# A change to a kernel

A Trainium2 kernel in raw Bass. Each change is traced through the code before it is run; then its result is given, and at the end why.

## The inputs

From the reference program:

~~~python
D_MODEL = 1024
BATCH = 1
SEQ = 1024
DEPTH = 1
ATT_HEADS = 6
ATT_HEAD_DIM = 64
ATT_WIDTH = ATT_HEADS * ATT_HEAD_DIM
IDX_HEADS = 4
IDX_DIM = 64
TOPK_MAX = 256
QBLOCK = 32
POOL_GROUPS = 4
POOL_GROUP_DIM = 64
POOL_WIDTH = POOL_GROUPS * POOL_GROUP_DIM
POOL_WINDOWS = (2, 4, 8, 16)
GLA_HEADS = 4
GLA_DK = 48
GLA_DV = 96
GLA_KEY_WIDTH = GLA_HEADS * GLA_DK
GLA_VAL_WIDTH = GLA_HEADS * GLA_DV
GLA_GATE_RANK = 16
GLA_TAU = 16.0
GLA_CHUNK = 64
MIX_WIDTH = ATT_WIDTH + POOL_WIDTH + GLA_VAL_WIDTH
EPS = 1e-6
IN_SPLITS = (
    ATT_WIDTH, ATT_WIDTH, ATT_WIDTH, ATT_WIDTH,
    IDX_HEADS * IDX_DIM, IDX_DIM, IDX_HEADS,
    POOL_WIDTH, POOL_WIDTH,
    GLA_KEY_WIDTH, GLA_KEY_WIDTH, GLA_VAL_WIDTH,
    GLA_GATE_RANK, GLA_VAL_WIDTH,
)
IN_WIDTH = sum(IN_SPLITS)
kernel_name = "hybrid_dsa_pool_gla_parallel"
_drawn_inputs = setup_inputs
def setup_inputs(seed: int = 0) -> dict:
    key = jax.random.key(seed)
    ks = jax.random.split(key, 12)
    f32 = jnp.float32
    x = jax.random.normal(ks[0], (BATCH, SEQ, D_MODEL), f32)
    norm_g = 1.0 + 0.05 * jax.random.normal(ks[1], (DEPTH, D_MODEL), f32)
    w_in = jax.random.normal(ks[2], (DEPTH, D_MODEL, IN_WIDTH), f32) * D_MODEL ** -0.5
    att_q_gain = 1.0 + 0.05 * jax.random.normal(ks[3], (DEPTH, ATT_HEAD_DIM), f32)
    att_k_gain = 1.0 + 0.05 * jax.random.normal(ks[4], (DEPTH, ATT_HEAD_DIM), f32)
    pool_w = jax.random.normal(ks[5], (DEPTH, POOL_GROUPS, POOL_GROUP_DIM, POOL_GROUP_DIM), f32) * POOL_GROUP_DIM ** -0.5
    pool_scale = 1.0 + 0.1 * jax.random.normal(ks[6], (DEPTH, POOL_WIDTH), f32)
    gla_w_gate = jax.random.normal(ks[7], (DEPTH, GLA_GATE_RANK, GLA_KEY_WIDTH), f32) * GLA_GATE_RANK ** -0.5
    gla_b_gate = 0.1 * jax.random.normal(ks[8], (DEPTH, GLA_KEY_WIDTH), f32)
    gla_out_gain = 1.0 + 0.05 * jax.random.normal(ks[9], (DEPTH, GLA_DV), f32)
    w_out = jax.random.normal(ks[10], (DEPTH, MIX_WIDTH, D_MODEL), f32) * MIX_WIDTH ** -0.5
    return {"x": x, "norm_g": norm_g, "w_in": w_in, "att_q_gain": att_q_gain,
            "att_k_gain": att_k_gain, "pool_w": pool_w, "pool_scale": pool_scale,
            "gla_w_gate": gla_w_gate, "gla_b_gate": gla_b_gate,
            "gla_out_gain": gla_out_gain, "w_out": w_out}
def setup_inputs(seed=0):
    import zlib
    import numpy as np
    out = dict(_drawn_inputs(seed))
    spreads = {}
    factors = {'att_q_gain': 8.0,
     'att_k_gain': 8.0,
     'gla_b_gate': 3.658,
     'gla_out_gain': 3.138,
     'pool_scale': 3.318}
    for name, (base, spread) in spreads.items():
        noise = np.random.default_rng([zlib.crc32(name.encode()), seed]).standard_normal(out[name].shape)
        drawn = base * np.exp(spread * noise) if base else spread * noise
        out[name] = __import__('jax').numpy.asarray(drawn.astype(out[name].dtype))
    for name, factor in factors.items():
        out[name] = (out[name] * factor).astype(out[name].dtype)
    return out
~~~

## The kernel

This version passes the check below. Parts that the changes do not touch are left out, as marked.

~~~python
from contextlib import ExitStack
import numpy as np
import concourse.bass as bass
from concourse import mybir
F32 = mybir.dt.float32
F32R = mybir.dt.float32r
BF16 = mybir.dt.bfloat16
U32 = mybir.dt.uint32
I32 = mybir.dt.int32
U8 = mybir.dt.uint8
ALU = mybir.AluOpType
ACT = mybir.ActivationFunctionType
AX = mybir.AxisListType
P = 128
S = 1024
D = 1024
T = S // P
K = D // P
EPS = 1e-6
HEADS, HD = 6, 64
PAIRS = HEADS // 2
IH, IDIM = 4, 64
TOPK = 256
T0 = TOPK // P
TS = T - T0
GH, GK, GV, RANK = 4, 48, 96, 16
GP = 64
TAU = 16.0
CH = 64
WB = 384
NEG = -3.0e38
NEGM = -1.0e30
IDXW = IH * IDIM + IDIM + IH + RANK
C0 = IDXW
CW = 3 * WB
A0 = C0 + CW
AW = 4 * WB
B0 = A0 + AW
BW = 512
WCOLS = B0 + 2 * WB
BLOCK_AT = [0] + [C0 + WB * i for i in range(3)] + [A0 + WB * i for i in range(6)]
BLOCK_W = [IDXW] + [WB] * 8 + [BW - WB]
NBLK = len(BLOCK_W)
NC_UNITS = 3 * T
MOFF = [P * t * (t + 1) // 2 for t in range(T + 1)]
SOFF = [MOFF[t] - MOFF[T0] for t in range(T + 1)]
PADL = 16
CI, CC, CTI, CTS, CON, CCH, CNT, CW1 = 0, 128, 256, 384, 512, 640, 642, 674
CONSTS = 676
class Chain:
    def __init__(self, engine, sem, after_loop_wait=None):
        self.engine, self.sem, self.n, self.off = engine, sem, 0, 0
        self.after_loop_wait = after_loop_wait
    def step(self, ins):
        ins.then_inc(self.sem, 1)
        self.n += 1
    def wait(self):
        self.engine.wait_ge(self.sem, self.off + self.n)
        if self.after_loop_wait and not isinstance(self.off, int):
            self.after_loop_wait(self.engine)
    def link(self, ins):
        self.step(ins)
        self.wait()
    def loop(self, i, stride):
        self.off, self.began, self.stride = i * stride, self.n, stride
    def end(self, rounds):
        assert self.n - self.began == self.stride, (self.n - self.began, self.stride)
        self.off = 0
        self.n += self.stride * (rounds - 1)
def program(nc, d):
    ctx = ExitStack()
    with ctx:
        def sb(name, shape, dt=F32):
            return ctx.enter_context(nc.sbuf_tensor(name, shape, dt))
        def sem(name):
            return ctx.enter_context(nc.semaphore(name))
        const = sb("const", [P, CONSTS])
        ident = const[:, CI:CI + P]
        causal = const[:, CC:CC + P]
        tri_upto = const[:, CTI:CTI + P]
        tri_after = const[:, CTS:CTS + P]
        ones = const[:, CON:CON + P]
        in_chunk = const[:, CCH:CCH + 2]
        pool_cnt = const[:, CNT:CNT + 32].rearrange("p (m t) -> p m t", m=2)
        pool_w1 = const[:, CW1:CW1 + 2]
        norm_g = sb("norm_g", [P, K])
        mask = sb("mask", [P, MOFF[T]], BF16)
        iw = sb("iw", [P, T, IH])
        gg = sb("gg", [P, T, RANK])
        ssx = sb("ssx", [P, T])
        rstd = sb("rstd", [P, T])
        rtmp = sb("rtmp", [P, 32])
        neghalf = sb("neghalf", [P, 32])
        qgain = sb("qgain", [P, HD])
        kgain = sb("kgain", [P, HD])
        gain_o = sb("gain_o", [P, GV])
        wg = sb("wg", [RANK + 1, GH * GK])
        pscale = sb("pscale", [P, 2])
        cnt = sb("cnt", [P, TS])
        pat = sb("pat", [P, TS], U32)
        cand = sb("cand", [P, TS], U32)
        inc = sb("inc", [P, TS], U32)
        bit = sb("bit", [P, TS], U32)
        need = sb("need", [P, TS])
        gss = sb("gss", [P, GH])
        grs = sb("grs", [P, GH])
        gdec = sb("gdec", [P, 4])
        dec = sb("dec", [P, 2, 4])
        mx = sb("mx", [P, 3])
        nmx = sb("nmx", [P, 3])
        rsum = sb("rsum", [P, PAIRS, T, 2])
        rinv = sb("rinv", [P, PAIRS, T, 2])
        ssq = sb("ssq", [P, 32])
        rqk = sb("rqk", [P, 32])
        kib = 1024
        placed = {}
        def place(items):
            with ExitStack() as layer:
                at = 0
                for name, shape, dt, first in sorted(items, key=lambda x: x[3]):
                    assert first >= at, (name, first, at)
                    if first > at:
                        layer.enter_context(nc.sbuf_tensor(f"gap_{name}", [P, first - at], U8))
                    placed[name] = layer.enter_context(nc.sbuf_tensor(name, shape, dt))
                    size = int(np.prod(shape[1:])) * {F32: 4, F32R: 4, BF16: 2, U8: 1}[dt]
                    at = first + (size + 31) // 32 * 32
                    placed.setdefault("top", 0)
                    placed["top"] = max(placed["top"], at)
        SC, RL, EV, GL = 124 * kib, 141 * kib, 150 * kib, 156 * kib
        place([("hT_hi", [P, K, S], F32R, 0), ("hT_lo", [P, K, S], F32R, 32 * kib),
               ("w_hi", [P, 2, K, WB], F32R, 64 * kib), ("w_lo", [P, 2, K, WB], F32R, 88 * kib),
               ("w_raw", [P, K, WB], F32, 112 * kib),
               ("scores", [P, SOFF[T]], F32, SC), ("relus", [P, 2, S], F32, RL),
               ("evac", [P, 4, WB], F32, EV),
               ("stage", [P, 2, 6, P], F32, GL), ("iqT", [P, IH, TS * P], F32R, GL + 6 * kib),
               ("ikT", [P, 2, S], F32R, GL + 18 * kib)])
        g = GL
        gla = []
        for name, shape, dt in (
                ("gin", [P, 2, CW], F32), ("ggs", [P, RANK], F32), ("ggT", [RANK + 1, P], F32), ("nl", [P, GH, GP], F32),
                ("sp_a", [P, GH, GK], F32), ("sp_r", [P, GH, GK], F32), ("eb", [P, GH, GK], F32),
                ("enb", [P, GH, GK], F32), ("ed", [P, GH, GK], F32), ("qs", [P, GH, GP], F32),
                ("ks", [P, GH, GP], F32), ("kd", [P, GH, GP], F32), ("qkT", [P, 2, 4, P], F32),
                ("kv", [P, 2, 2, 2, GV], F32), ("state", [P, 5, 2, GV], F32),
                ("att", [P, GH, P], F32), ("osb", [P, 2, GH, GV], F32), ("osq", [P, GH, GV], F32),
                ("yT", [P, 3, P], F32)):
            gla.append((name, shape, dt, g))
            g += int(np.prod(shape[1:])) * 4
        place(gla)
        place([("xT_raw", [P, 4, S], F32, SC), ("x_ring", [P, 2, D], F32, RL)])
        place([("uT", [P, 2, PADL + S], F32, SC), ("zT", [P, 2, S], F32, SC + 8320),
               ("win", [P, 2, PADL + S], F32, RL)])
        place([("rdiag", [P, T, P], F32, RL), ("rstdB", [P, S], F32, EV), ("wpd", [P, 2, P], F32, EV + 4 * kib)])
        place([("wo_hi", [P, K, 512], F32R, 0), ("wo_lo", [P, K, 512], F32R, 16 * kib),
               ("wo_raw", [P, 4, 512], F32, 32 * kib), ("mixA", [P, PAIRS, S], F32, 40 * kib),
               ("kT", [P, 2, 2, S], F32R, 56 * kib), ("v", [P, T, PAIRS * P], F32, 72 * kib),
               ("qT", [P, 2, S], F32R, 88 * kib), ("prob", [P, 3, S], F32, 96 * kib),
               ("oT_a", [P, S], F32, 108 * kib), ("gate", [P, T, PAIRS * P], F32, 112 * kib),
               ("mix_raw", [P, K - PAIRS, S], F32, 124 * kib), ("oT_b", [P, S], F32, 144 * kib),
               ("probT", [P, 2, T, P], F32, 148 * kib),
               ("raw_qk", [P, 2, T, P], F32, GL), ("sq", [P, 2, T, P], F32, GL + 8 * kib),
               ("qk_st", [P, 2, 2, T, P], F32, GL + 16 * kib)])
        place([("mix_hi", [P, K, S], F32R, 52 * kib), ("mix_lo", [P, K, S], F32R, 84 * kib),
               ("res", [P, 4, 512], F32, 116 * kib), ("outb", [P, 4, 512], F32, 148 * kib),
               ("wo_hi2", [P, K, 512], F32R, GL), ("wo_lo2", [P, K, 512], F32R, GL + 16 * kib)])
        v_ = placed
        hT_hi, hT_lo, w_hi, w_lo, w_raw = (v_[n] for n in ("hT_hi", "hT_lo", "w_hi", "w_lo", "w_raw"))
        scores, relus, evac, stage, iqT, ikT = (v_[n] for n in ("scores", "relus", "evac", "stage", "iqT", "ikT"))
        (gin, ggs, ggT, nl, sp_a, sp_r, eb, enb, ed, qs, ks, kd, qkT, kv, state, att, osb, osq, yT) = (
            v_[n[0]] for n in gla)
        xT_raw, x_ring, uT, zT, win, rdiag, rstdB, wpd = (
            v_[n] for n in ("xT_raw", "x_ring", "uT", "zT", "win", "rdiag", "rstdB", "wpd"))
        (wo_hi, wo_lo, wo_raw, mixA, qT, kT, prob, probT, v, gate, raw_qk, sq, qk_st, mix_hi, mix_lo, res,
         outb, mix_raw, wo_hi2, wo_lo2) = (v_[n] for n in (
             "wo_hi", "wo_lo", "wo_raw", "mixA", "qT", "kT", "prob", "probT", "v", "gate", "raw_qk", "sq",
# ... lines 176 to 179 left out
        whole = ctx.enter_context(nc.sbuf_tensor("region", [P, v_["top"]], U8))
        del whole
        pA = ctx.enter_context(nc.psum_tensor("pA", [P, 2, 512], F32))
        pB = ctx.enter_context(nc.psum_tensor("pB", [P, 2, 512], F32))
        p4, p5, p6, p7 = (ctx.enter_context(nc.psum_tensor(f"p{i}", [P, 512], F32)) for i in range(4, 8))
        bank = [pA[:, 0, :], pA[:, 1, :], pB[:, 0, :], pB[:, 1, :], p4[:, :], p5[:, :], p6[:, :], p7[:, :]]
        proj_c = nc.dram_tensor("proj_c", [S, CW], F32).ap()
        proj_a = nc.dram_tensor("proj_a", [S, AW], F32).ap()
        pool_d = nc.dram_tensor("pool_d", [2, P, S], F32).ap()
        gla_d = nc.dram_tensor("gla_d", [3, P, P + S], F32).ap()
# ... lines 190 to 201 left out
        dve_done, act_done, pool_done = sem("dve_done"), sem("act_done"), sem("pool_done")
        gin_in = [sem(f"gin_in{i}") for i in range(2)]
        ggs_ready = sem("ggs_ready")
        ggT_made, z_made, sums_made, qkT_made, att_made, o_made, y_turned = (
            sem(n) for n in ("ggT_made", "z_made", "sums_made", "qkT_made", "att_made", "o_made", "y_turned"))
# ... lines 207 to 232 left out
        SMALL = 8 * 16
        NU = NC_UNITS + 4 * T
        NDOT = TS * IH
        NBK = NU // 4 * 16
        OUT_ORDER = [3, 4, 5, 6, 7, 0, 1, 2]
        OUT_TILES = [0, 1, 2, 3, 6, 4, 5, 7]
        YB_BANK = [1, 3, 6, 7]
        def flat(ap):
            return ap.rearrange("p a n -> p (a n)")
        def tiles(t0, n=1):
            return slice(t0 * P, (t0 + n) * P)
        def idx_kept_after(t):
            return t + 1 if t < T0 else T0 + 2 * (t + 1 - T0)
        def groups(t):
            return [range(a, min(a + 4, t + 1)) for a in range(0, t + 1, 4)]
        STEPS = HEADS * T
        QK_ROUND = 10
# ... lines 250 to 269 left out
        def wait_kept(engine, no):
            engine.wait_ge(kept_act if by_act[no] else kept_dve, sum(a == by_act[no] for a in by_act[:no + 1]))
        def group_bank(no):
            return bank[(4, 5, 7)[no % 3]]
        def last_prob_group(s):
            return max(no for (step, _), no in prob_group.items() if step == s)
        def alone(engine):
            engine.sem_inc(passed, 1)
        @block.sync
        def _(sp):
            def load_w(n_at, width, k):
                return sp.dma_start(w_raw[:, k, 0:width], d["w"][k * P:(k + 1) * P, n_at:n_at + width])
# ... lines 282 to 307 left out
            for i in range(4):
                sp.wait_ge(spilled[i], NC_UNITS // 4 * 16)
            with sp.Fori(0, 2) as it:
                for b in range(2):
                    blk = it * 2 + b
                    for j in range(2):
                        sp.wait_ge(y_done, it * 4 + (2 * b + j) + 1)
                        sp.dma_start(gin[:, j, :], proj_c[bass.ds((blk * 2 + j) * P, P), :]).then_inc(gin_in[j], 16)
                    for t in range(T):
                        sp.wait_ge(proj_kept, it * 16 + (NC_UNITS + 8 * b + t + 1))
                        sp.dma_start(proj_a[tiles(t), bass.ds(blk * WB, WB)], evac[:, t % 4, :]).then_inc(spilled[t % 4], 16)
                        sp.wait_ge(w_ready, it * 16 + (K * (5 + b) + t + 1))
                        sp.dma_start(w_raw[:, t, :], d["w"][t * P:(t + 1) * P, bass.ds(blk * WB + (A0 + 2 * WB), WB)]).then_inc(w_in[t], 16)
                        if t in (0, 7):
                            j = t // 7
                            sp.wait_ge(y_kept, it * 4 + (2 * b + j + 2))
                            alone(sp)
                            sp.dma_start(gla_d[:, :, bass.ds((blk * 2 + j) * P, P)].rearrange("c p n -> p c n"),
# ... lines 326 to 337 left out
            def load_qk(p):
                for w in range(2):
                    sp.dma_start(raw_qk[:, w, :, :], proj_a[:, w * WB + p * P:w * WB + p * P + P].rearrange("(t p) n -> p t n", p=P)).then_inc(qk_in, 16)
# ... lines 341 to 345 left out
            def load_wo(n):
                k, half = n % K, n // K
                if n >= 4:
                    sp.wait_ge(wo_ready, n - 3)
                sp.dma_start(wo_raw[:, n % 4, :], d["w_out"][OUT_ORDER[k] * P:(OUT_ORDER[k] + 1) * P,
                                                            512 * half:512 * half + 512]).then_inc(wo_in[n % 4], 16)
            def swap(h):
                for half in range(2):
                    wait_kept(sp, head_group[h, 1 + 2 * half])
                    cols = slice(512 * half, 512 * half + 512)
                    for a, b in ((0, HD), (HD, 0)):
                        sp.dma_start(kT[a:a + HD, h % 2, 1, cols].bitcast(F32), kT[b:b + HD, h % 2, 0, cols].bitcast(F32)).then_inc(swapped[half], 16)
# ... lines 358 to 382 left out
            def out_at(u):
                return (tiles(OUT_TILES[u]), slice(0, 512)) if u < T else (tiles(u - T), slice(512, 1024))
# ... lines 385 to 394 left out
        def _(pe):
            def project(out, t, buf, width, first_k=0, last_k=K, ready=None):
                for k in range(first_k, last_k):
                    if ready is not None:
                        pe.wait_ge(w_ready, ready + k + 1)
                    for n, (a, w) in enumerate(((hT_hi, w_hi), (hT_hi, w_lo), (hT_lo, w_hi))):
                        last = nc.tensor.matmul(out, a[:, k, tiles(t)], w[:, buf, k, 0:width],
                                                start=(k == 0 and n == 0), stop=(k == K - 1 and n == 2))
                return last
# ... lines 404 to 421 left out
            def dots(n):
                t, h = T0 + n // IH, n % IH
                width = (t + 1) * P
                if n >= 2:
                    pe.wait_ge(dots_relu, n - 1)
                dst = (pA, pB)[n % 2]
                for c in range(0, width, 512):
                    w = min(512, width - c)
                    for m in range(2):
                        last = nc.tensor.matmul(dst[:, c // 512, 0:w], iqT[:, h, (t - T0) * P:(t - T0 + 1) * P],
                                                ikT[:, m, c:c + w], start=(m == 0), stop=(m == 1))
                last.then_inc(dots_made, 1)
# ... lines 434 to 443 left out
            pe.wait_ge(gla_clear, 1)
            def gla(stage_no, i, j, rounds):
                if stage_no == 1:
                    if j == 0:
# ... lines 448 to 450 left out
                if stage_no == 2:
                    pe.wait_ge(ggT_kept, i + 1)
                    nc.tensor.matmul(bank[1][:, 0:GH * GK], ggT[:, :], wg[:, :], start=True, stop=True).then_inc(z_made, 1)
                if stage_no == 3:
                    pe.wait_ge(nl_done, i + 1)
# ... lines 456 to 463 left out
                if stage_no == 4:
# ... lines 465 to 471 left out
                    for c in range(2):
                        rows = slice(CH * c, CH * c + CH)
                        for h in range(GH):
                            p, hh = h // 2, h % 2
                            last = nc.tensor.matmul(bank[6 + c][GP * hh:GP * hh + GP, GV * p:GV * p + GV], kd[rows, h, :],
                                                    gin[rows, j, WB + GV * h:WB + GV * h + GV], start=True, stop=True)
                    last.then_inc(qkT_made, 1)
                if stage_no == 5:
# ... lines 480 to 488 left out
                if stage_no == 6:
# ... lines 490 to 493 left out
                    for h in (0, 2, 1, 3):
                        p, hh = h // 2, h % 2
                        rows = slice(GP * hh, GP * hh + GK)
                        cols = slice(GV * p, GV * p + GV)
                        o_bank = bank[3 * (1 + hh)]
                        nc.tensor.matmul(o_bank[:, cols], att[:, h, :], gin[:, j, WB + GV * h:WB + GV * h + GV],
                                         start=True, stop=False, skip_group_check=True)
                        for c in range(2):
# ... lines 502 to 504 left out
                if stage_no == 7:
# ... lines 506 to 508 left out
                    last.then_inc(y_turned, 1)
            with pe.Fori(0, 2) as it:
                for b in range(2):
                    for t in range(T):
                        pe.wait_ge(proj_kept, it * 16 + (NC_UNITS + 8 * b + t - 1))
                        project(bank[4 + t % 2][:, 0:WB], t, b, WB, ready=it * 16 + K * (4 + b) if t == 0 else None).then_inc(proj_made, 1)
                        if t == 0:
                            gla(7, it * 4 + (2 * b - 1), 1, None)
                        if t < 6:
                            gla(t + 1, it * 4 + 2 * b, 0, it * 2 + b)
                        if 0 < t < 7:
                            gla(t, it * 4 + (2 * b + 1), 1, it * 2 + b)
                        if t == 7:
                            gla(7, it * 4 + 2 * b, 0, None)
            for u in range(8):
                m, half = u // 2, u % 2
                if u == 1:
                    gla(7, T - 1, 1, None)
                    pe.wait_ge(rdiag_ready, 1)
                    pe.wait_ge(y_kept, T + 1)
# ... lines 529 to 613 left out
            def out(t, k, w_hi_, w_lo_):
                for n, (a, w) in enumerate(((mix_hi, w_hi_), (mix_hi, w_lo_), (mix_lo, w_hi_))):
                    last = nc.tensor.matmul(bank[t], a[:, k, tiles(t)], w[:, k, :],
                                            start=(k == 0 and n == 0), stop=(k == K - 1 and n == 2))
                return last
# ... lines 619 to 644 left out
        def _(act):
            own = Chain(act, act_done)
            for t in range(T):
                act.wait_ge(x_in[t % 2], 16 * (t // 2 + 1))
                nc.scalar.activation(x_ring[:, t % 2, :], x_ring[:, t % 2, :], ACT.Square,
                                     accum_out=ssx[:, t:t + 1]).then_inc(x_squared, 1)
            for s, n in ((y_kept, 1), (y_out, 16)):
                act.sem_inc(s, n)
            for t in range(T):
                act.wait_ge(idx_turned, t + 1)
                if t >= T0:
                    nc.scalar.activation(iqT[:, :, (t - T0) * P:(t - T0 + 1) * P],
                                         bank[t].rearrange("p (h n) -> p h n", h=IH), ACT.Copy).then_inc(idx_kept, 1)
                nc.scalar.activation(ikT[:, :, tiles(t)],
                                     bank[t if t < T0 else t - T0][:, 0:2 * P].rearrange("p (m n) -> p m n", m=2),
                                     ACT.Copy).then_inc(idx_kept, 1)
            def relu(n):
                t = T0 + n // IH
                act.wait_ge(dots_made, n + 1)
                if n >= 2:
                    act.wait_ge(dots_added, n - 1)
                src = flat((pA, pB)[n % 2][:, :, :])
                nc.scalar.activation(relus[:, n % 2, 0:(t + 1) * P], src[:, 0:(t + 1) * P], ACT.Relu).then_inc(dots_relu, 1)
            def keep(u_off, u, t, func, spills):
                act.wait_ge(proj_made, u_off + (u + 1))
                if spills is not None:
                    act.wait_ge(spilled[u % 4], spills)
                nc.scalar.activation(evac[:, u % 4, :], bank[4 + u % 2][:, 0:WB], func,
                                     scale=rstd[:, t:t + 1]).then_inc(proj_kept, 1)
            for n in range(1, 4):
                for t in range(T):
                    u = (n - 1) * T + t
                    if n == 1 and t < TS:
                        for h in range(IH):
                            relu(t * IH + h)
                    keep(0, u, t, ACT.Silu if n == 3 else ACT.Copy, 16 * (u // 4) if u >= 4 else None)
            act.wait_ge(gla_clear, 1)
            def turn_in(i, tile_at):
                nc.scalar.activation(ggs[:, :], gg[:, bass.ds(tile_at, 1), :].rearrange("p a n -> p (a n)"), ACT.Copy).then_inc(ggs_ready, 1)
            def gla(stage_no, i, j):
                if stage_no == 1:
                    act.wait_ge(ggT_made, i + 1)
                    nc.scalar.activation(ggT[0:RANK, :], bank[0][0:RANK, 0:P], ACT.Copy).then_inc(ggT_kept, 1)
                if stage_no == 2:
                    act.wait_ge(z_made, i + 1)
                    z = bank[1][:, 0:GH * GK].rearrange("p (h n) -> p h n", h=GH)
                    nc.scalar.activation(sp_r[:, :, :], z, ACT.Relu, scale=-1.0)
                    own.link(nc.scalar.activation(sp_a[:, :, :], z, ACT.Abs))
                    own.link(nc.scalar.activation(sp_a[:, :, :], sp_a[:, :, :], ACT.Exp, scale=-1.0))
                    nc.scalar.activation(sp_a[:, :, :], sp_a[:, :, :], ACT.Ln, bias=1.0).then_inc(sp_kept, 1)
                if stage_no == 3:
                    act.wait_ge(sums_made, i + 1)
                    upto = bank[2][:, 0:256].rearrange("p (h n) -> p h n", h=GH)[:, :, 0:GK]
                    after = bank[2][:, 256:512].rearrange("p (h n) -> p h n", h=GH)[:, :, 0:GK]
                    nc.scalar.activation(eb[:, :, :], upto, ACT.Exp, scale=-1.0 / TAU)
                    nc.scalar.activation(enb[:, :, :], upto, ACT.Exp, scale=1.0 / TAU)
                    nc.scalar.activation(ed[:, :, :], after, ACT.Exp, scale=-1.0 / TAU)
                    nc.scalar.activation(gdec[:, :], bank[0][:, 0:4], ACT.Exp, scale=-1.0 / TAU).then_inc(exps_kept, 1)
                if stage_no == 4:
                    act.wait_ge(qkT_made, i + 1)
                    src = bank[3].rearrange("p (a n) -> p a n", a=4)
                    nc.scalar.activation(qkT[:, j, 0:2, :], src[:, 0:2, :], ACT.Copy, scale=float(GK) ** -0.5)
                    nc.scalar.activation(qkT[:, j, 2:4, :], src[:, 2:4, :], ACT.Copy).then_inc(qkT_kept, 1)
                    for c in range(2):
                        last = nc.scalar.activation(flat(kv[:, j, c, :, :]), bank[6 + c][:, 0:2 * GV], ACT.Copy)
                    last.then_inc(kv_kept, 1)
                if stage_no == 5:
                    act.wait_ge(att_made, i + 1)
                    for hh in range(2):
                        dst = att[:, :, :].rearrange("p (a b) n -> p b a n", b=2)[:, hh]
                        src = bank[2 - hh][:, 0:2 * P].rearrange("p (a n) -> p a n", a=2)
                        for c in range(2):
                            r = slice(CH * c, CH * c + CH)
                            last = nc.scalar.activation(dst[r, :, r], src[r, :, r], ACT.Copy)
                    last.then_inc(att_kept, 1)
                if stage_no == 6:
                    act.wait_ge(o_made, i + 1)
                    for h in range(GH):
                        nc.scalar.activation(osq[:, h, :], bank[3 * (1 + h % 2)][:, GV * (h // 2):GV * (h // 2) + GV], ACT.Square,
                                             accum_out=gss[:, h:h + 1])
                    for hh in range(2):
                        last = nc.scalar.activation(osb[:, j, :, :].rearrange("p (a b) n -> p b a n", b=2)[:, hh],
                                                    bank[3 * (1 + hh)][:, 0:2 * GV].rearrange("p (a n) -> p a n", a=2), ACT.Copy)
                    last.then_inc(o_kept, 1)
                if stage_no == 7:
                    act.wait_ge(y_turned, i + 2)
                    act.wait_ge(y_out, i * 16 + 32)
                    nc.scalar.activation(flat(yT[:, :, :]), bank[3 * j][:, 0:3 * P], ACT.Copy).then_inc(y_kept, 1)
            with act.Fori(0, 2) as it:
                own.loop(it, 2 * 2 * 2)
                for b in range(2):
                    for t in range(T):
                        if t < 2:
                            if t == 1:
                                act.wait_ge(ggT_made, it * 4 + (2 * b + 1))
                            turn_in(None, it * 4 + (2 * b + t))
                        act_u = NC_UNITS + 8 * b + t
                        keep(it * 16, act_u, t, ACT.Copy, it * 64 + 16 * (act_u // 4))
                        if t == 0:
                            gla(7, it * 4 + (2 * b - 1), 1)
                        if t < 6:
                            gla(t + 1, it * 4 + 2 * b, 0)
                        if 0 < t < 7:
                            gla(t, it * 4 + (2 * b + 1), 1)
                        if t == 7:
                            gla(7, it * 4 + 2 * b, 0)
                own.end(2)
            gla(7, T - 1, 1)
            for i in range(4):
                act.wait_ge(spilled[i], NBK)
            act.wait_ge(rstdB_made, 1)
            nc.scalar.activation(rstdB[:, :], flat(pA[:, :, :]), ACT.Copy).then_inc(rstdB_ready, 1)
            def squares(p):
                act.wait_ge(qk_in, p * 32 + 32)
                for w in range(2):
                    last = nc.scalar.activation(flat(sq[:, w, :, :]), flat(raw_qk[:, w, :, :]), ACT.Square)
                last.then_inc(qk_squared, 1)
            def mix_high(k):
                c = OUT_ORDER[k]
                if c >= PAIRS:
                    act.wait_ge(mix_in, 16 * (K - PAIRS))
                if k == 1:
                    act.wait_ge(pv_made, STEPS)
                if c < PAIRS:
                    act.wait_ge(mixA_done, c + 1)
                src = mix_raw[:, k, :] if c >= PAIRS else mixA[:, c, :]
                nc.scalar.activation(mix_hi[:, k, :], src, ACT.Copy).then_inc(mixhi_ready, 1)
            squares(0)
            for u in range(4, 8):
                act.wait_ge(pf_kept, u + 1)
                z = zT[:, (u - 4) // 2, 512 * (u % 2):512 * (u % 2) + 512]
                nc.scalar.activation(z, z, ACT.Silu).then_inc(silu_done, 1)
                if u == 4:
                    act.wait_ge(qk_split, 2)
                    squares(1)
            def keep_groups(i):
                for no, kind, what in plan[i + 1]:
                    if by_act[no]:
                        act.wait_ge(turned, no + 1)
                        if kind == "head":
                            (h, n) = what
                            dst = (kT[:, h % 2, 0, :] if n % 2 else qT[:, h % 2, :])[:, 512 * (n // 2):512 * (n // 2) + 512]
                        else:
                            s, grp = what
                            dst = flat(probT[:, s % 2, grp[0]:grp[-1] + 1, :])
                            if s >= 2:
                                act.wait_ge(pv_made, s - 1)
                        nc.scalar.activation(dst, group_bank(no)[:, 0:dst.shape[-1]], ACT.Copy).then_inc(kept_act, 1)
            keep_groups(-1)
            act.wait_ge(z_in, 16)
            nc.scalar.activation(flat(gate[:, :, :]), flat(gate[:, :, :]), ACT.Silu).then_inc(gate_silu, 1)
            for i in range(STEPS + 4):
# ... lines 797 to 804 left out
                if i < STEPS:
                    h, t = i // T, i % T
                    act.wait_ge(max_ready, i + 1)
                    nc.scalar.activation(prob[:, i % 3, 0:(t + 1) * P], prob[:, i % 3, 0:(t + 1) * P], ACT.Exp,
                                         bias=nmx[:, i % 3:i % 3 + 1], accum_out=rsum[:, h // 2, t, h % 2:h % 2 + 1]).then_inc(prob_done, 1)
                if i < STEPS + 3:
                    keep_groups(i)
# ... lines 812 to 819 left out
        def _(dve):
# ... lines 821 to 845 left out
            for n in range(NDOT):
# ... lines 847 to 852 left out
                else:
                    dve.wait_ge(dots_added, n)
                    vec.scalar_tensor_tensor(out=sc, in0=relus[:, n % 2, 0:(t + 1) * P], scalar=wgt, in1=sc,
                                             op0=ALU.mult, op1=ALU.add).then_inc(dots_added, 1)
                if h == IH - 1:
                    dve.wait_ge(dots_added, n + 1)
                    diag = scores[:, SOFF[t] + t * P:SOFF[t + 1]]
                    own.step(vec.tensor_tensor(diag, diag, causal, ALU.add))
            own.wait()
            def count(thresholds, op, dst):
                for t in range(T0, T):
                    at = thresholds if isinstance(thresholds, float) else thresholds[:, t - T0:t - T0 + 1]
                    last = vec.tensor_scalar(out=seen[:, SOFF[t]:SOFF[t + 1]], in0=scores[:, SOFF[t]:SOFF[t + 1]], scalar1=at,
                                             scalar2=None, op0=op, op1=ALU.add, accum_out=dst[:, t - T0:t - T0 + 1])
                link(last)
            link(vec.memset(bit[:, :], 1 << 30))
# ... lines 869 to 880 left out
            count(thr, ALU.is_gt, cnt)
            link(vec.tensor_scalar(need[:, :], cnt[:, :], -1.0, float(TOPK), ALU.mult, ALU.add))
            for t in range(T0, T):
                sc, m = scores[:, SOFF[t]:SOFF[t + 1]], mask[:, MOFF[t]:MOFF[t + 1]]
                width, at = (t + 1) * P, slice(t - T0, t - T0 + 1)
                eq, upto = relus[:, 0, 0:width], relus[:, 1, 0:width]
                link(vec.tensor_scalar(eq, sc, thr[:, at], None, ALU.is_equal))
                link(vec.tensor_tensor_scan(out=upto, data0=eq, data1=eq, initial=0.0, op0=ALU.add, op1=ALU.max))
                link(vec.scalar_tensor_tensor(out=eq, in0=upto, scalar=need[:, at], in1=eq, op0=ALU.is_le, op1=ALU.mult))
                link(vec.scalar_tensor_tensor(out=upto, in0=sc, scalar=thr[:, at], in1=eq, op0=ALU.is_gt, op1=ALU.add))
                link(vec.tensor_scalar(m, upto, -NEGM, NEGM, ALU.mult, ALU.add))
            link(vec.memset(mask[:, MOFF[1]:MOFF[1] + P], 0.0))
            for t in range(T0):
# ... lines 894 to 902 left out
            def keep(u):
                dve.wait_ge(pf_made, u + 1)
                m, half = u // 2, u % 2
                cols = slice(512 * half, 512 * half + 512)
                dst = uT[:, m, PADL + 512 * half:PADL + 512 * half + 512] if m < 2 else zT[:, m - 2, cols]
                vec.tensor_tensor(dst, bank[4 + u % 2], rstdB[:, cols], ALU.mult).then_inc(pf_kept, 1)
            def add_shifted(dst, src, shift, rows):
                link(vec.tensor_tensor(dst[rows, shift:PADL + S], src[rows, shift:PADL + S], src[rows, 0:PADL + S - shift], ALU.add))
            def pool(m):
                dve.wait_ge(pf_kept, 2 * m + 2)
# ... lines 913 to 928 left out
            def sums(p):
                dve.wait_ge(qk_squared, p + 1)
                vec.tensor_reduce(ssq[:, :], sq[:, :, :, :].rearrange("p w t (h n) -> p (w t h) n", h=2), axis=AX.X,
                                  op=ALU.add).then_inc(qk_summed, 1)
            keep(0)
            sums(0)
# ... lines 935 to 973 left out
            def mix_low(k):
                c = OUT_ORDER[k]
                dve.wait_ge(mixhi_ready, k + 1)
                src = mix_raw[:, k, :] if c >= PAIRS else mixA[:, c, :]
                vec.tensor_tensor(mix_lo[:, k, :], src, mix_hi[:, k, :].bitcast(F32), ALU.subtract).then_inc(mixlo_ready, 1)
            g_all = gate[:, :, :].rearrange("p t (h n) -> p t h n", n=HD)
            for i in range(STEPS + 4):
                if i < STEPS:
# ... lines 982 to 986 left out
                    vec.tensor_tensor_reduce(out=prob[:, i % 3, 0:width], in0=flat((pA, pB)[i % 2][:, :, :])[:, 0:width],
                                             in1=mask[:, MOFF[t]:MOFF[t + 1]], scale=1.0, scalar=NEG, op0=ALU.add, op1=ALU.max,
                                             accum_out=mx[:, i % 3:i % 3 + 1]).then_inc(logits_read, 1)
                    dve.wait_ge(logits_read, i + 1)
                    vec.tensor_scalar(nmx[:, i % 3:i % 3 + 1], mx[:, i % 3:i % 3 + 1], -1.0, None, ALU.mult).then_inc(max_ready, 1)
# ... lines 992 to 1005 left out
            for u in range(2 * T):
                dve.wait_ge(out_made, u + 1)
                dve.wait_ge(res_in[u % 4], 16 * (u // 4 + 1))
                if u >= 4:
                    dve.wait_ge(out_out[u % 4], 16 * (u // 4))
                vec.tensor_tensor(outb[:, u % 4, :], bank[OUT_TILES[u] if u < T else u - T], res[:, u % 4, :], ALU.add).then_inc(out_added, 1)
        @block.gpsimd
        def _(pool):
            own = Chain(pool, pool_done, alone)
            link = own.link
            gp = nc.gpsimd
            def split_w(buf, k, width, arrived):
                pool.wait_ge(w_in[k], arrived)
                if not isinstance(arrived, int):
                    alone(pool)
                link(gp.tensor_scalar(w_hi[:, buf, k, 0:width], w_raw[:, k, 0:width], 1.0, 1.0, ALU.mult, ALU.mult))
                gp.tensor_tensor(w_lo[:, buf, k, 0:width], w_raw[:, k, 0:width], w_hi[:, buf, k, 0:width].bitcast(F32),
                                 ALU.subtract).then_inc(w_ready, 1)
            own.step(gp.memset(neghalf[:, :], -0.5))
            for n in range(5):
                if n == 2:
                    pool.wait_ge(x_squared, T)
                    link(gp.tensor_scalar(rtmp[:, 0:T], ssx[:, :], 1.0 / D, EPS, ALU.mult, ALU.add))
                    gp.tensor_tensor(rstd[:, :], rtmp[:, 0:T], neghalf[:, 0:T], ALU.pow).then_inc(rstd_ready, 1)
                    pool.wait_ge(idx_made, T)
                if n > 2:
                    pool.wait_ge(proj_made, T * (n - 2))
                for k in range(K):
                    split_w(n % 2, k, BLOCK_W[n], 16 * (n + 1))
            pool.wait_ge(dots_made, NDOT)
            for buf, val in ((nl, 0.0), (qs, 0.0), (ks, 0.0), (kd, 0.0), (att, 0.0)):
                gp.memset(buf[:, :, :], val)
            gp.memset(osb[:, 1, :, :], 0.0)
            gp.memset(state[:, 4, :, :], 0.0)
            link(gp.memset(ggT[:, :], 1.0))
            pool.sem_inc(gla_clear, 1)
            def gla(stage_no, i, j, rounds):
                if stage_no == 2:
                    pool.wait_ge(sp_kept, i + 1)
                    gp.tensor_tensor(nl[:, :, 0:GK], sp_a[:, :, :], sp_r[:, :, :], ALU.add).then_inc(nl_done, 1)
                if stage_no == 3:
                    pool.wait_ge(exps_kept, i + 1)
                    pool.wait_ge(gin_in[j], rounds * 16 + 16)
                    q = gin[:, j, 0:GH * GK].rearrange("p (h n) -> p h n", h=GH)
                    k = gin[:, j, GH * GK:2 * GH * GK].rearrange("p (h n) -> p h n", h=GH)
                    gp.tensor_tensor(qs[:, :, 0:GK], q, eb[:, :, :], ALU.mult)
                    gp.tensor_tensor(ks[:, :, 0:GK], k, enb[:, :, :], ALU.mult)
                    gp.tensor_tensor(kd[:, :, 0:GK], k, ed[:, :, :], ALU.mult)
                    gp.tensor_scalar(dec[:, j, :], gdec[:, :], 1.0, 1.0, ALU.mult, ALU.mult).then_inc(scaled_done, 1)
                if stage_no == 4:
                    pool.wait_ge(kv_kept, i + 1)
                    pool.wait_ge(scaled_done, i + 1)
                    alone(pool)
                    if j == 0:
                        link(gp.tensor_scalar(flat(state[:, 0, :, :]), flat(state[:, 4, :, :]), 1.0, 1.0, ALU.mult, ALU.mult))
                    for c in range(2):
                        n = 2 * j + c
                        for p in range(2):
                            own.step(gp.tensor_scalar(state[:, n + 1, p, :], state[:, n, p, :], dec[:, j, 2 * p + c:2 * p + c + 1], 1.0, ALU.mult, ALU.mult))
                        own.wait()
                        own.step(gp.tensor_tensor(flat(state[:, n + 1, :, :]), flat(state[:, n + 1, :, :]), flat(kv[:, j, c, :, :]), ALU.add))
                        own.wait()
                    pool.sem_inc(state_done, 1)
                if stage_no == 5:
                    pool.wait_ge(att_kept, i + 1)
                    alone(pool)
                    gp.affine_select(out=att[:, :, :], in_=att[:, :, :], compare_op=ALU.is_ge, fill=0.0, base=0,
                                     pattern=[[0, GH], [1, P]], channel_multiplier=-1).then_inc(masked_done, 1)
                if stage_no == 6:
                    pool.wait_ge(o_kept, i + 1)
                    alone(pool)
                    link(gp.tensor_scalar(grs[:, :], gss[:, :], 1.0 / GV, EPS, ALU.mult, ALU.add))
                    link(gp.tensor_tensor(grs[:, :], grs[:, :], neghalf[:, 0:GH], ALU.pow))
                    link(gp.tensor_tensor(osb[:, j, :, :], osb[:, j, :, :], grs[:, :, None].broadcast_to([P, GH, GV]), ALU.mult))
                    link(gp.tensor_tensor(osb[:, j, :, :], osb[:, j, :, :], gain_o[:, None, :].broadcast_to([P, GH, GV]), ALU.mult))
                    z = gin[:, j, 2 * WB:3 * WB]
                    gp.tensor_tensor(flat(osb[:, j, :, :]), flat(osb[:, j, :, :]), z, ALU.mult).then_inc(y_done, 1)
            with pool.Fori(0, 2) as it:
                own.loop(it, 2 * (K + 1 + 2 * 6 + 2 * 4))
                for b in range(2):
                    pool.wait_ge(proj_made, it * 16 + T * (3 + b))
                    for t in range(T):
                        split_w((b + 1) % 2, t, WB, it * 32 + 16 * (6 + b))
                        if t < 7:
                            gla(t + 1, it * 4 + 2 * b, 0, it * 2 + b)
                        if t > 0:
                            gla(t, it * 4 + (2 * b + 1), 1, it * 2 + b)
                own.end(2)
            for i in range(4):
                pool.wait_ge(spilled[i], NBK)
            link(gp.memset(wpd[:, :, :], 0.0))
            pool.sem_inc(wpd_clear, 1)
            pool.wait_ge(proj_made, T * 7)
            for k in range(K):
                split_w(1, k, BLOCK_W[9], 16 * 10)
            def norm_qk(p):
                pool.wait_ge(qk_in, p * 32 + 32)
                pool.wait_ge(qk_summed, p + 1)
                link(gp.tensor_scalar(rtmp[:, :], ssq[:, :], 1.0 / HD, EPS, ALU.mult, ALU.add))
                link(gp.tensor_tensor(rqk[:, :], rtmp[:, :], neghalf[:, :], ALU.pow))
                link(gp.tensor_scalar(rqk[:, 0:2 * T], rqk[:, 0:2 * T], HD ** -0.5, 1.0, ALU.mult, ALU.mult))
                for w in range(2):
                    raw = raw_qk[:, w, :, :].rearrange("p t (h n) -> p (t h) n", h=2)
                    nrm = sq[:, w, :, :].rearrange("p t (h n) -> p (t h) n", h=2)
                    link(gp.tensor_tensor(nrm, raw, rqk[:, 2 * T * w:2 * T * w + 2 * T, None].broadcast_to([P, 2 * T, HD]), ALU.mult))
                    own.step(gp.tensor_tensor(nrm, nrm, (qgain, kgain)[w][:, None, :].broadcast_to([P, 2 * T, HD]), ALU.mult))
                own.wait()
                pool.sem_inc(qk_normed, 1)
            def split_qk(h):
                if h >= 2:
                    pool.wait_ge(turned, head_group[h - 2, 3] + 1)
                for w in range(2):
                    st = qk_st[:, w, h % 2, :, :]
                    src = sq[:, w, :, HD * (h % 2):HD * (h % 2) + HD]
                    link(gp.tensor_scalar(st[:, :, 0:HD].bitcast(F32R), src, 1.0, 1.0, ALU.mult, ALU.mult))
                    last = gp.tensor_tensor(st[:, :, HD:P], src, st[:, :, 0:HD], ALU.subtract)
                last.then_inc(qk_split, 1)
            def split_wo(n, hi, lo):
                pool.wait_ge(wo_in[n % 4], 16 * (n // 4 + 1))
                k = n % K
                link(gp.tensor_scalar(hi[:, k, :], wo_raw[:, n % 4, :], 1.0, 1.0, ALU.mult, ALU.mult))
                gp.tensor_tensor(lo[:, k, :], wo_raw[:, n % 4, :], hi[:, k, :].bitcast(F32), ALU.subtract).then_inc(wo_ready, 1)
            norm_qk(0)
            split_qk(0)
            split_qk(1)
            norm_qk(1)
            split_qk(2)
            for n in range(4):
                split_wo(n, wo_hi, wo_lo)
            split_qk(3)
            norm_qk(2)
            split_qk(4)
            for n in range(4, K):
                split_wo(n, wo_hi, wo_lo)
            split_qk(5)
            pool.wait_ge(turned, head_group[HEADS - 1, 3] + 1)
            for n in range(K, 2 * K):
                split_wo(n, wo_hi2, wo_lo2)
def kernel(x, norm_g, w_in, att_q_gain, att_k_gain, pool_w, pool_scale, gla_w_gate, gla_b_gate,
           gla_out_gain, w_out):
    import concourse.bacc as bacc
    from concourse.bass_utils import run_bass_kernel_spmd as run
    def cols(a, b):
        return np.asarray(w_in)[0][:, a:b]
    def rows(a, n):
        return np.ascontiguousarray(np.broadcast_to(np.asarray(a).reshape(1, n), (P, n)))
    at = np.cumsum([0, 384, 384, 384, 384, 256, 64, 4, 256, 256, 192, 192, 384, 16, 384])
    aq, _, _, _, iq, _, iw, pu, _, gq, _, gv, gg, gz, end = at
    w = np.concatenate([cols(iq, pu), cols(gg, gz), cols(gq, gg), cols(gz, end), cols(aq, iq), cols(pu, gq),
                        np.zeros((D, WCOLS - B0 - BW), np.float32)], axis=1)
    j, i = np.arange(P)[:, None], np.arange(P)[None, :]
    same = (j // CH) == (i // CH)
    tok = np.arange(PADL)
    wins = [(2, 4), (8, 16)]
    cnt_ = np.zeros((P, 2, PADL), np.float32)
    w1 = np.zeros((P, 2), np.float32)
# ... lines 1162 to 1170 left out
    arrays = {
        "x": x0, "xT": np.ascontiguousarray(x0.T),
        "norm_g": np.ascontiguousarray(np.asarray(norm_g)[0].reshape(K, P).T),
        "w": np.ascontiguousarray(w), "const": const,
        "qgain": rows(att_q_gain, HD), "kgain": rows(att_k_gain, HD), "gain_o": rows(gla_out_gain, GV),
        "pscale": np.ascontiguousarray(np.asarray(pool_scale)[0].reshape(2, P).T),
        "w_gate": np.ascontiguousarray(np.asarray(gla_w_gate)[0]),
        "b_gate": np.ascontiguousarray(np.asarray(gla_b_gate)[0].reshape(1, GH * GK)),
        "pool_w": np.ascontiguousarray(np.asarray(pool_w)[0]),
        "w_out": np.ascontiguousarray(np.asarray(w_out)[0]),
    }
    nc = bacc.Bacc("TRN2", target_bir_lowering=False, num_devices=1)
    d = {n: nc.dram_tensor(f"in_{n}", a.shape, F32, kind="ExternalInput").ap() for n, a in arrays.items()}
    d["out"] = nc.dram_tensor("out_dram", (S, D), F32, kind="ExternalOutput").ap()
# ... lines 1185 to 1188 left out
~~~

## The check

Each version is built for the chip and then run in the instruction-level simulator with its race detector on. The run must end, and the outputs must be finite and agree with the reference within bounds. A version can fail by a data race, a semaphore race, a deadlock, NaN or inf, wrong values, a read of memory that it has not written, or a refusal by the build. The simulator fills memory that was never written with NaN and refuses most reads of bytes that still belong to an earlier tile. The race detector takes semaphore waits and drains, with what follows from them, as order. Queue order serves between TensorE's matmuls and transposes, except in the row-tile case below; on another engine it does not order a compute instruction's write after an earlier compute instruction's read, whatever the distance. It also counts as data races, when nothing orders them, two engines on one PSUM bank and 32-partition quadrant, reads included; two matmuls from different row tiles of one tiling mode into one bank and quadrant; and two Pool instructions in which different Q7 cores both read or both write the same 16 partitions, the cores being counted from each operand's start partition. A wait on an engine's compute instruction covers its earlier compute instructions. Most reads of SBUF or PSUM bytes last written under another tensor's name are refused, padding included.

## Change 1, to the kernel above

~~~diff
--- before.py
+++ after.py
@@ -102,7 +102,7 @@
         inc = sb("inc", [P, TS], U32)
         bit = sb("bit", [P, TS], U32)
         need = sb("need", [P, TS])
-        gss = sb("gss", [P, GH])
+        gss = sb("gss", [P, 2, GH])
         grs = sb("grs", [P, GH])
         gdec = sb("gdec", [P, 4])
         dec = sb("dec", [P, 2, 4])
@@ -721,7 +721,7 @@
                     act.wait_ge(o_made, i + 1)
                     for h in range(GH):
                         nc.scalar.activation(osq[:, h, :], bank[3 * (1 + h % 2)][:, GV * (h // 2):GV * (h // 2) + GV], ACT.Square,
-                                             accum_out=gss[:, h:h + 1])
+                                             accum_out=gss[:, j, h:h + 1])
                     for hh in range(2):
                         last = nc.scalar.activation(osb[:, j, :, :].rearrange("p (a b) n -> p b a n", b=2)[:, hh],
                                                     bank[3 * (1 + hh)][:, 0:2 * GV].rearrange("p (a n) -> p a n", a=2), ACT.Copy)
@@ -1074,7 +1074,7 @@
                 if stage_no == 6:
                     pool.wait_ge(o_kept, i + 1)
                     alone(pool)
-                    link(gp.tensor_scalar(grs[:, :], gss[:, :], 1.0 / GV, EPS, ALU.mult, ALU.add))
+                    link(gp.tensor_scalar(grs[:, :], gss[:, j, :], 1.0 / GV, EPS, ALU.mult, ALU.add))
                     link(gp.tensor_tensor(grs[:, :], grs[:, :], neghalf[:, 0:GH], ALU.pow))
                     link(gp.tensor_tensor(osb[:, j, :, :], osb[:, j, :, :], grs[:, :, None].broadcast_to([P, GH, GV]), ALU.mult))
                     link(gp.tensor_tensor(osb[:, j, :, :], osb[:, j, :, :], gain_o[:, None, :].broadcast_to([P, GH, GV]), ALU.mult))
@@ -1086,9 +1086,11 @@
                     pool.wait_ge(proj_made, it * 16 + T * (3 + b))
                     for t in range(T):
                         split_w((b + 1) % 2, t, WB, it * 32 + 16 * (6 + b))
+                        if t == 5:
+                            gla(5, it * 4 + (2 * b + 1), 1, it * 2 + b)
                         if t < 7:
                             gla(t + 1, it * 4 + 2 * b, 0, it * 2 + b)
-                        if t > 0:
+                        if 0 < t != 5:
                             gla(t, it * 4 + (2 * b + 1), 1, it * 2 + b)
                 own.end(2)
             for i in range(4):
~~~

### Trace

1. Hunks.
 - Hunk 1: `gss` goes from `[P, GH]` to `[P, 2, GH]`, 16 to 32 bytes per partition.
 - Hunk 2: ACT stage 6 writes its sums to `gss[:, j, h:h + 1]`.
 - Hunk 3: Pool stage 6 reads `gss[:, j, :]` into `grs`.
 - Hunk 4: at t = 5, Pool issues stage 5 of the odd tile (`att`, `att_kept`, `masked_done`) before stage 6 of the even tile (`o_kept`, `osb[:, 0]`, `y_done`).

2. Space. In 32-byte slots the printed small tensors come to about 15648 bytes. The gla layer is 36928 bytes, so it ends at 159744 + 36928 = 196672. The sum is 212320 of the about 208 KiB usable that the Trainium skill gives for SBUF. A 32-byte slot held the old `gss` already; unpadded, growth would be 16 of about 500 spare bytes. Lines 176 to 179 are left out and unchanged.

3. Operands. `gss[:, j, h:h + 1]` is [P, 1] fp32 in SBUF, and `gss[:, j, :]` is [P, 4], matching `grs`. Each half's four columns are written by `for h in range(GH)` with the same j before the `o_kept` increment. Pool's `pool.wait_ge(o_kept, i + 1)` precedes the read, so no unwritten byte is read.

4. Loop by hand. `0 < t != 5` means t > 0 and t is not 5.
 - t = 0: stage 1 even.
 - t = 4: stage 5 even, stage 4 odd.
 - t = 5: stage 5 odd, stage 6 even.
 - t = 6: stage 7 even (nothing on Pool), stage 6 odd.
 - t = 7: stage 7 odd, nothing.
 
 Every stage still runs once per tile. Chain links per b: 8 from `split_w`, 1 + 12 from stage 4, 8 from stage 6, giving 29. The stride `2 * (K + 1 + 2 * 6 + 2 * 4)` is 58, so the assertion in `end` holds.

5. Does Pool now wait for something behind itself? At it = 0, b = 0, t = 5 it waits `att_kept >= 2`. ACT at t = 5 runs `keep`, stage 6 even (`o_made >= 1`), then stage 5 odd (`att_made >= 2`). PE at t = 5 issues stage 6 even, then stage 5 odd. The even mask was issued by Pool at t = 4, and the even state update at t = 3. ACT's stage 6 has no wait on `y_done`. PE's stage 5 and stage 6 waits are left out and unchanged. The printed lines close no cycle; for it = 1, b = 1 the values are `att_kept >= 8` and `o_kept >= 7`, with the same order.

6. Semaphore values. Masks still come even then odd, and `y_done` increments come even at t = 5, odd at t = 6. Can `o_kept` already be 2 when Pool waits for 1? Yes, since the odd mask now goes first. Both increments come from ACT, even first, so reaching 1 still implies the even one. The sync waits on `y_done` keep their meaning for `gin` reuse.

7. What did the old order protect? Formerly the odd mask followed Pool's even stage 6, so ACT's odd stage 6 could not overwrite the sums too early. Now ACT odd stage 6 can run beside Pool even stage 6. `gss` then splits: ACT writes bytes 16 to 31, Pool reads 0 to 15. `osb` is already indexed by j, and `grs` is touched by Pool alone. `osq` is written by ACT alone.

8. PSUM. Did PE's odd stage 6, writing banks 3 and 6, rely on Pool having waited for even `o_kept`? The new mask waits for odd `att_kept`, which ACT increments after even stage 6; a wait on an engine's compute instruction covers its earlier compute instructions. So `masked_done` still carries those ACT reads, if PE takes it there; that wait is left out.

9. `att` itself. ACT overwrites it for the odd tile after waiting `o_made` for the even tile, so PE's even reads are finished. Pool masks after `att_kept`. The two swapped Pool stages share no buffer, and all their operands start at partition 0, so the same cores serve the same partitions.

10. Reuse in the next block. ACT rewrites `gss[:, 0, :]` at the following t = 5, behind the new even tile's mask, which Pool issues after the linked old read. For j = 1, the mask at the next t = 5 follows Pool's odd stage 6 of t = 6. `osb[:, 0]` is rewritten after ACT's stage 7 waited `y_turned`.

11. Weighing. The riskiest new access is ACT's odd accumulation during Pool's even read; `accum_out=gss[:, j, h:h + 1]` makes the bytes disjoint. No deadlock, count fault or lost bank order shows. The remaining doubt is in PE's unprinted waits. The forecast is a pass.

Verdict before the run: it passes the check (chance of passing: 91 in 100).

### Result

The version passed the check.

## Why change 1 passed

A near version failed with a data race:

~~~text
RaceCondition: Single-core race (core 0)
WRITE(gss) without proper synchronization with prior op READ(gss) which is Pool instruction #134, but this WRITE is only synchronized with Pool instructions through #133.
Prior Instruction I-6234 :  PL TensorScalarPtr out=[dt.float32@grs_set:[[4, 128], [1, 4]]] in=[dt.float32@gss_set:[[4, 128], [1, 4]], 0.010416666666666666, 0.000001] op0=AluOpType.mult reverse0=False op1=AluOpType.add reverse1=False apply_transpose=False is_tensor_scalar_addr=False is_scalar_tensor_tensor=False is_tensor_tensor_scan=False negate_second_output=False  update:S[pool_done]++1
[cut]
~~~

From that version to this one:

~~~diff
--- before.py
+++ after.py
@@ -103,5 +103,5 @@
         bit = sb("bit", [P, TS], U32)
         need = sb("need", [P, TS])
-        gss = sb("gss", [P, GH])
+        gss = sb("gss", [P, 2, GH])
         grs = sb("grs", [P, GH])
         gdec = sb("gdec", [P, 4])
@@ -722,5 +722,5 @@
                     for h in range(GH):
                         nc.scalar.activation(osq[:, h, :], bank[3 * (1 + h % 2)][:, GV * (h // 2):GV * (h // 2) + GV], ACT.Square,
-                                             accum_out=gss[:, h:h + 1])
+                                             accum_out=gss[:, j, h:h + 1])
                     for hh in range(2):
                         last = nc.scalar.activation(osb[:, j, :, :].rearrange("p (a b) n -> p b a n", b=2)[:, hh],
@@ -1075,5 +1075,5 @@
                     pool.wait_ge(o_kept, i + 1)
                     alone(pool)
-                    link(gp.tensor_scalar(grs[:, :], gss[:, :], 1.0 / GV, EPS, ALU.mult, ALU.add))
+                    link(gp.tensor_scalar(grs[:, :], gss[:, j, :], 1.0 / GV, EPS, ALU.mult, ALU.add))
                     link(gp.tensor_tensor(grs[:, :], grs[:, :], neghalf[:, 0:GH], ALU.pow))
                     link(gp.tensor_tensor(osb[:, j, :, :], osb[:, j, :, :], grs[:, :, None].broadcast_to([P, GH, GV]), ALU.mult))
~~~

The change issues the odd tile's stage 5, whose `affine_select` raises `masked_done`, before the even tile's stage 6 at t = 5. In the kernel before the change, that mask followed the even `gss` read on Pool, so an ACT write reached through the odd mask came after the read.

With the new order the mask proves nothing about the read. `accum_out=gss[:, j, h:h + 1]` and the Pool read `gss[:, j, :]` keep it right: ACT's odd write takes bytes 16 to 31 while Pool reads bytes 0 to 15. Each half is reused one block later, behind a mask that Pool issues after the old read.

The near version keeps one `gss` of four columns. Its message names the Pool read `TensorScalarPtr`, instruction #134, and a write ordered only through #133. Likely #133 is the odd mask and the write is ACT's odd accumulation; the printed part of the message does not name them. The listed hunks are the difference between the two versions.

The deciding rule, that a wait on an engine's compute instruction covers its earlier compute instructions and not its later ones, comes from the check and the message. The Trainium skill (Trainium Architecture — The Big Picture) likewise says that engines run in parallel and meet only through semaphores.

The trace in hindsight. The forecast was right. Step 7 decided it: the old mask order guarded `gss`, and the j index replaces that guard. Recounts agree: 15648 + 196672 = 212320, about 500 below the usable limit of about 212,800; 29 links per b and 58 per round; `att_kept >= 8` and `o_kept >= 7` in the last block. Steps 5 and 8 leaned on PE waits in left-out stage 5 and 6 lines, and both said that these lines are left out; step 7 needs the same link from `masked_done` to `o_made`. The pass settles those doubts for the simulator, and the near message, ordering the write through #133 only, fits that link. A chip was not run.

To carry over. When a stage that releases another engine is moved ahead of a stage that reads a shared buffer, list every buffer that the old order guarded and check that each is now split by tile index or guarded by another wait, including its reuse in the next block.
